# A change to a kernel

A Trainium2 kernel in raw Bass. Each change is traced through the code before it is run; then its result is given, and at the end why.

## The inputs

From the reference program:

~~~python
D_MODEL = 1024
BATCH = 1
SEQ = 1024
DEPTH = 1
HEAD_DIM = 64
NSA_HEADS = 8
NSA_KV_GROUPS = 2
NSA_HPG = NSA_HEADS // NSA_KV_GROUPS
NSA_WIDTH = NSA_HEADS * HEAD_DIM
CMP_BLOCK = 32
CMP_STRIDE = 16
SLC_BLOCK = 64
SLC_TOPK = 16
WIN = 512
FORCE_SCORE = 1.0e4
DIL_HEADS = 8
DIL_WIDTH = DIL_HEADS * HEAD_DIM
DIL_PATTERNS = ((128, 1), (512, 4), (2048, 16))
Q_BLOCK = 128
RMS_EPS = 1e-6
N_ALIBI_HEADS = NSA_HEADS + DIL_HEADS
C_NSA_Q = NSA_WIDTH
C_NSA_KV = 6 * NSA_KV_GROUPS * HEAD_DIM
C_NSA_GATE = 3 * NSA_HEADS
C_NSA_Z = NSA_WIDTH
C_DIL_QKV = 3 * DIL_WIDTH
C_DIL_Z = DIL_WIDTH
C_MERGE = 2 * D_MODEL
C_IN = C_NSA_Q + C_NSA_KV + C_NSA_GATE + C_NSA_Z + C_DIL_QKV + C_DIL_Z + C_MERGE
kernel_name = 'nsa_dilated_hybrid_block'
_drawn_inputs = setup_inputs
def setup_inputs(seed: int = 0) -> dict:
    key = jax.random.key(seed)
    ks = jax.random.split(key, 13)
    hd = HEAD_DIM
    def nrm(k, shape, scale):
        return jax.random.normal(k, shape, jnp.float32) * scale
    return {
        'x': nrm(ks[0], (BATCH, SEQ, D_MODEL), 1.0),
        'norm_g': 1.0 + nrm(ks[1], (DEPTH, D_MODEL), 0.05),
        'w_in': nrm(ks[2], (DEPTH, D_MODEL, C_IN), D_MODEL ** -0.5),
        'cmp_pos_k': nrm(ks[3], (DEPTH, CMP_BLOCK, hd), 0.1),
        'cmp_w1_k': nrm(ks[4], (DEPTH, CMP_BLOCK, hd, hd), (CMP_BLOCK * hd) ** -0.5),
        'cmp_w2_k': nrm(ks[5], (DEPTH, hd, hd), hd ** -0.5),
        'cmp_pos_v': nrm(ks[6], (DEPTH, CMP_BLOCK, hd), 0.1),
        'cmp_w1_v': nrm(ks[7], (DEPTH, CMP_BLOCK, hd, hd), (CMP_BLOCK * hd) ** -0.5),
        'cmp_w2_v': nrm(ks[8], (DEPTH, hd, hd), hd ** -0.5),
        'w_br_nsa': nrm(ks[9], (DEPTH, NSA_WIDTH, D_MODEL), NSA_WIDTH ** -0.5),
        'w_br_dil': nrm(ks[10], (DEPTH, DIL_WIDTH, D_MODEL), DIL_WIDTH ** -0.5),
        'w_out': nrm(ks[11], (DEPTH, D_MODEL, D_MODEL), D_MODEL ** -0.5),
        'final_g': 1.0 + nrm(ks[12], (D_MODEL,), 0.05),
    }
def setup_inputs(seed=0):
    import zlib
    import numpy as np
    out = dict(_drawn_inputs(seed))
    spreads = {}
    factors = {'norm_g': 3.587, 'cmp_pos_k': 8.0, 'cmp_w1_k': 3.6, 'cmp_w2_k': 3.553, 'cmp_pos_v': 5.347}
    for name, (base, spread) in spreads.items():
        noise = np.random.default_rng([zlib.crc32(name.encode()), seed]).standard_normal(out[name].shape)
        drawn = base * np.exp(spread * noise) if base else spread * noise
        out[name] = __import__('jax').numpy.asarray(drawn.astype(out[name].dtype))
    for name, factor in factors.items():
        out[name] = (out[name] * factor).astype(out[name].dtype)
    return out
~~~

## The kernel

This version passes the check below. Parts that the changes do not touch are left out, as marked.

~~~python
import concourse.bass as bass
from concourse import mybir
from contextlib import ExitStack
P = 128
D = 1024
T = 1024
NT = T // P
KT = D // P
DH = 64
NH = 8
NG = 2
HPG = NH // NG
CMP_BLOCK, CMP_STRIDE = 32, 16
NCMP = (T - CMP_BLOCK) // CMP_STRIDE + 1
# ... lines 15 to 17 left out
MROW = 96
KBR = 3
VS = 2 * DH
LOG_DEGREE = 8
NEAR = 5
NEG = -1.0e38
# ... lines 24 to 26 left out
C_GATE, C_ZN, C_DQ, C_DK, C_DV, C_ZD, C_MG = 1280, 1304, 1816, 2328, 2840, 3352, 3864
NGATE = 3 * NH
U_KSLC, U_KWIN, U_Q, U_DQ, U_DK = 0, 1, 2, 6, 10
NUNIT = 14
def program(nc, x, norm_g, w_in, pos_k, w1_k, w2_k, pos_v, w1_v, w2_v, w_br_nsa, w_br_dil, w_out, final_g,
            ident_in, masks_in, kaug_in, kaug_cmp_in, qaug_in, dil_log_in, out):
    f32, r32, b16 = mybir.dt.float32, mybir.dt.float32r, mybir.dt.bfloat16
    ALU, ACT, AX = mybir.AluOpType, mybir.ActivationFunctionType, mybir.AxisListType
    import numpy as np
    LN2 = float(np.log(2.0))
    LOG_POLY = [float(c) for c in np.polynomial.chebyshev.Chebyshev.interpolate(
        lambda u: np.log(1.5 + u), LOG_DEGREE, domain=[-0.5, 0.5]).convert(kind=np.polynomial.Polynomial).coef]
    w_in_v = w_in[0].rearrange("(k p) c -> p k c", p=P)
    x_v = x[0].rearrange("(n p) d -> n p d", p=P)
    out_v = out[0].rearrange("(n p) d -> n p d", p=P)
# ... lines 42 to 47 stand in the diff
            return ctx.enter_context(nc.sbuf_tensor(name, shape, dt))
        def sem(ctx, name):
            return ctx.enter_context(nc.semaphore(name))
        ps = top.enter_context(nc.psum_tensor("ps", [P, 4, 1024], f32))
        psf = ps[:, :, :].rearrange("p s c -> p (s c)")
        ident = sbuf(top, "ident", [P, P])
        identb = sbuf(top, "identb", [P, P], b16)
        identr = sbuf(top, "identr", [P, P], r32)
        o_nsa = sbuf(top, "o_nsa", [P, NH // 2, T])
        xh = sbuf(top, "xh", [P, KT, T], r32)
        xl = sbuf(top, "xl", [P, KT, T], r32)
        LOG_STEPS = (6, LOG_DEGREE)
        def log_step(dve, done, count, op, *args):
            if count > 0:
                dve.wait_ge(done, count)
            op(*args).then_inc(done, 1)
        def log_parts(dve, dst, src, tmp, least, done, base):
            a, b, c = tmp
            bits = mybir.dt.int32
            log_step(dve, done, base, nc.vector.tensor_scalar, a, src, least, None, ALU.max)
            log_step(dve, done, base + 1, nc.vector.tensor_scalar, b.bitcast(bits), a.bitcast(bits), 0x7FFFFF, 0x3F800000,
                     ALU.bitwise_and, ALU.bitwise_or)
            log_step(dve, done, base + 2, nc.vector.tensor_scalar, a.bitcast(bits), a.bitcast(bits), 23, None, ALU.logical_shift_right)
            log_step(dve, done, base + 3, nc.vector.tensor_scalar, dst, a.bitcast(bits), -127.0, LN2, ALU.add, ALU.mult)
            log_step(dve, done, base + 4, nc.vector.tensor_scalar, b, b, -1.5, None, ALU.add)
            log_step(dve, done, base + 5, nc.vector.tensor_scalar, c, b, LOG_POLY[LOG_DEGREE], None, ALU.mult)
        def log_polynomial(dve, dst, tmp, done, base):
            _, b, c = tmp
            for k in range(LOG_DEGREE - 1, 0, -1):
                log_step(dve, done, base + LOG_DEGREE - 1 - k, nc.vector.scalar_tensor_tensor, c, c, LOG_POLY[k], b, ALU.add, ALU.mult)
            log_step(dve, done, base + LOG_DEGREE - 1, nc.vector.scalar_tensor_tensor, dst, c, LOG_POLY[0], dst, ALU.add, ALU.add)
        scope_v = ExitStack()
        masks = sbuf(scope_v, "masks", [P, 4 * P + NT * CP + T], b16)
        m_diag, m_win, m_diag_t, m_win_t = (masks[:, i * P:(i + 1) * P] for i in range(4))
        m_cmp, m_cmp_t = masks[:, 4 * P:4 * P + NT * CP], masks[0:CP, 4 * P + NT * CP:]
        v_nsa = sbuf(scope_v, "v_nsa", [P, NT, 2, NG, VS], r32)
        lgate = sbuf(scope_v, "lgate", [P, NT, KBR, NH])
        kc = sbuf(scope_v, "kc", [P, NG, 2, CP], r32)
        vc = sbuf(scope_v, "vc", [CP, NG, VS], r32)
        scope = ExitStack()
# ... lines 88 to 93 left out
        evh = [sbuf(scope, f"evh{i}", [P, T], r32) for i in range(2)]
        evl = [sbuf(scope, f"evl{i}", [P, T], r32) for i in range(2)]
        src = sbuf(scope, "src", [P, 2, T])
# ... lines 97 to 103 left out
        gates = sbuf(scope, "gates", [P, NT, NGATE])
        lg_tmp = [sbuf(scope, f"lg_tmp{i}", [P, NT, NGATE]) for i in range(3)]
        gel = sbuf(scope, "gel", [P, 3, CP])
        xt = [srcb[:, 0:16, :].rearrange("p a b -> p (a b)"), srcb[:, 16:32, :].rearrange("p a b -> p (a b)")]
        xn = [src[:, 0, :], src[:, 1, :]]
        gb = w1bd[:, 0:8, :].rearrange("p a b -> p (a b)")
        junk = w1bd[:, 8:16, :].rearrange("p a b -> p (a b)")
        stat = sbuf(scope, "stat", [P, 4, NT])
        TU = [(C_KCMP, "src0"), (C_VCMP, "src1"), (C_KSLC, U_KSLC), (C_KWIN, U_KWIN)]
        TU += [(C_Q + P * i, U_Q + i) for i in range(4)]
        TD = [(C_DQ + P * i, U_DQ + i) for i in range(4)] + [(C_DK + P * i, U_DK + i) for i in range(4)]
# ... lines 115 to 121 stand in the diff
        for step in PLAN:
            piece0.append(a)
            use0.append(b)
            tun.append(c)
            spill.append(d)
            a += NPIECE[step[0]]
            b += NUSE[step[0]]
            c += step[0] == "t"
            d += (step[0] == "t" and not isinstance(step[2], str)) or (step[0] == "n" and step[1] == 1) * NT
# ... lines 131 to 136 stand in the diff
        s_w1 = sem(scope, "s_w1")
        s_cst = sem(scope, "s_cst")
        s_sq, s_ms, s_rt, s_ri, s_xs, s_xn = (sem(scope, n) for n in ("s_sq", "s_ms", "s_rt", "s_ri", "s_xs", "s_xn"))
        s_zero = sem(scope, "s_zero")
        s_blk = sem(scope, "s_blk")
        s_whi, s_wlo = sem(scope, "s_whi"), sem(scope, "s_wlo")
        s_mm = sem(scope, "s_mm")
        s_hi, s_lo = sem(scope, "s_hi"), sem(scope, "s_lo")
        s_sp = [sem(scope, f"s_sp{i}") for i in range(2)]
        s_kc = sem(scope, "s_kc")
        s_gel, s_tanh, s_hid = sem(scope, "s_gel"), sem(scope, "s_tanh"), sem(scope, "s_hid")
        s_pos = sem(scope, "s_pos")
        s_gate, s_log = sem(scope, "s_gate"), sem(scope, "s_log")
        block = nc.Block()
        with block:
            def words(ap):
                return ap.bitcast(f32)
            def pieces(i):
                step = PLAN[i]
# ... lines 156 to 161 left out
            def _(sp):
# ... lines 163 to 168 left out
                for i, pos in enumerate((pos_k, pos_v)):
                    for g in range(NG):
# ... lines 171 to 173 left out
                for i, step in enumerate(PLAN):
# ... lines 175 to 187 left out
            def raw_count(p):
                count = 0
                for i, step in enumerate(PLAN):
# ... lines 191 to 195 left out
            def halves(i, buf_t, buf_n, q):
                step = PLAN[i]
# ... lines 198 to 203 left out
            def _(pool):
                pool.dma_start(masks[:, :], masks_in).then_inc(s_aug, 16)
                pool.dma_start(identr[:, :], ident_in).then_inc(s_aug, 16)
                for g in range(NG):
                    pool.dma_start(kc[DH:MROW + 2 * KBR, g, 1, :], kaug_cmp_in).then_inc(s_aug, 16)
                pool.memset(w2bd[:, :, :], 0.0).then_inc(s_zero, 1)
                pool.wait_ge(s_zero, 1)
                for i, w2 in enumerate((w2_k, w2_v)):
                    for g in range(NG):
                        pool.dma_start(w2bd[g * DH:(g + 1) * DH, i, g * DH:(g + 1) * DH], w2[0]).then_inc(s_w1, 16)
                pool.wait_ge(s_xn, NT)
                pool.memset(w1bd[:, :, :], 0.0).then_inc(s_zero, 1)
                pool.wait_ge(s_zero, 2)
# ... lines 217 to 222 stand in the diff
                        pool.wait_ge(s_lo, use0[i] + 1)
                        pool.dma_start(qk_hi[step[2]], words(evh[ns % 2][:, :])).then_inc(s_sp[ns % 2], 16)
                        pool.dma_start(qk_lo[step[2]], words(evl[ns % 2][:, :])).then_inc(s_sp[ns % 2], 16)
                        ns += 1
                    if step == ("n", 1):
                        for n in range(NT):
                            pool.wait_ge(s_lo, use0[i] + n + 1)
                            pool.dma_start(v_dil[n * P:(n + 1) * P, :, 0, :],
# ... lines 231 to 234 left out
                    if step == ("c", 0):
                        pool.wait_ge(s_mm, use0[i] + 1)
                        for g in range(NG):
                            pool.dma_start(w1bd[g * DH:(g + 1) * DH, :, g * DH:(g + 1) * DH],
                                           w1_v[0].rearrange("l d e -> d l e")).then_inc(s_w1, 16)
                    if step == ("c", 1):
                        pool.wait_ge(s_lo, use0[i] + 1)
                        for g in range(NG):
                            for r in range(2):
                                pool.dma_start(words(kc[r * DH:(r + 1) * DH, g, 0, :]), words(cth[g * DH:(g + 1) * DH, :])).then_inc(s_kc, 16)
                            pool.dma_start(words(kc[0:DH, g, 1, :]), words(ctl[g * DH:(g + 1) * DH, :])).then_inc(s_kc, 16)
                pool.wait_ge(s_sp[0], 16 * ns)
# ... lines 247 to 252 stand in the diff
                nc.scalar.activation(identb[:, :], ident[:, :], ACT.Copy).then_inc(s_cst, 1)
                def sumsq(n):
                    act.wait_ge(s_x[n % 2], 16 * (n // 2 + 1))
                    if n:
                        act.wait_ge(s_sq, n)
                    nc.scalar.activation(junk, xt[n % 2], ACT.Square, accum_out=stat[:, 0, n:n + 1]).then_inc(s_sq, 1)
                    act.wait_ge(s_ms, n + 1)
                    nc.scalar.activation(stat[:, 2, n:n + 1], stat[:, 1, n:n + 1], ACT.Sqrt).then_inc(s_rt, 1)
# ... lines 261 to 267 left out
                def split(i):
                    step = PLAN[i]
                    for q in range(NPIECE[step[0]]):
                        p = piece0[i] + q
                        act.wait_ge(s_raw[p % NRAW], raw_count(p))
                        if step[0] == "t" and tun[i] >= 2:
                            before = max(j for j in range(i) if PLAN[j][0] == "t" and tun[j] == tun[i] - 2)
                            act.wait_ge(s_mm, use0[before] + 1)
                        if step == ("n", 1):
                            act.wait_ge(s_mm, use0[PLAN.index(("n", 0))] + NT)
                        s, h = halves(i, wth, wnh, q)
                        nc.scalar.activation(h, s, ACT.Copy).then_inc(s_whi, 1)
                def evict(i):
                    step = PLAN[i]
# ... lines 282 to 292 left out
                    elif step[0] == "n":
                        for n in range(NT):
                            u = use0[i] + n
                            act.wait_ge(s_mm, u + 1)
                            if step[1] == 0:
                                nc.scalar.activation(gates[:, n, 0:2 * NH], ps[:, u % 4, 256 + NH:256 + NGATE], ACT.Sigmoid).then_inc(s_gate, 1)
                                nc.scalar.activation(gates[:, n, 2 * NH:NGATE], ps[:, u % 4, 256:256 + NH], ACT.Sigmoid).then_inc(s_gate, 1)
# ... lines 300 to 305 left out
                    else:
# ... lines 307 to 316 left out
                        else:
                            nc.scalar.activation(vc[:, :, 0:DH], ps[0:DH, u % 4, 0:P].rearrange("p (g d) -> p g d", g=NG),
                                                 ACT.Copy).then_inc(s_hi, 1)
                split(0)
                for i in range(len(PLAN)):
                    if i + 1 < len(PLAN) and PLAN[i + 1][0] != "c":
# ... lines 323 to 325 left out
            def _(dve):
# ... lines 327 to 341 left out
                def split(i):
                    for q in range(NPIECE[PLAN[i][0]]):
# ... lines 344 to 348 left out
                def evict(i):
                    step = PLAN[i]
# ... lines 351 to 373 left out
                    else:
# ... lines 375 to 391 left out
                        else:
                            nc.vector.tensor_tensor(vc[:, :, DH:VS], ps[0:DH, u % 4, 0:P].rearrange("p (g d) -> p g d", g=NG),
                                                    vc[:, :, 0:DH].bitcast(f32), ALU.subtract).then_inc(s_lo, 1)
                def blocks(c):
                    if c == 1:
                        dve.wait_ge(s_mm, use0[PLAN.index(("c", 0))] + 1)
# ... lines 398 to 403 left out
                                                posT[:, c, r * CMP_STRIDE:(r + 1) * CMP_STRIDE].unsqueeze(2).to_broadcast([P, CMP_STRIDE, NCMP]),
                                                ALU.add).then_inc(s_blk, 1)
                split(0)
                for i in range(len(PLAN)):
                    if i + 1 < len(PLAN) and PLAN[i + 1][0] != "c":
                        split(i + 1)
                    if i == 1:
                        nc.vector.memset(srcb[:, :, NCMP:CP], 0.0).then_inc(s_blk, 1)
                        blocks(0)
# ... lines 413 to 422 stand in the diff
                def slot_free(u):
                    if u >= 4:
                        pe.wait_ge(s_lo, u - 3)
                for n in range(NT):
                    slot_free(n)
                    pe.wait_ge(s_xn, n + 1)
                    for k in range(KT):
                        last = nc.tensor.transpose(ps[:, n % 4, k * P:(k + 1) * P], xn[n % 2][:, k * P:(k + 1) * P], ident[:, :])
                    last.then_inc(s_mm, 1)
                pe.wait_ge(s_lo, NT)
                for i, step in enumerate(PLAN):
                    if step[0] == "t":
# ... lines 435 to 437 left out
                        for half in range(2):
                            cols = slice(half * 512, half * 512 + 512)
# ... lines 440 to 444 left out
                    elif step[0] == "n":
                        pe.wait_ge(s_wlo, piece0[i] + 4)
                        w = nwidth(step[1])
                        for n in range(NT):
                            u = use0[i] + n
                            slot_free(u)
                            rows = slice(n * P, n * P + P)
                            for k in range(KT):
                                nc.tensor.matmul(ps[:, u % 4, 0:w], xh[:, k, rows], wnh[:, k, 0:w], start=(k == 0), stop=False)
                                nc.tensor.matmul(ps[:, u % 4, 0:w], xh[:, k, rows], wnl[:, k, 0:w], start=False, stop=False)
                                last = nc.tensor.matmul(ps[:, u % 4, 0:w], xl[:, k, rows], wnh[:, k, 0:w], start=False, stop=(k == KT - 1))
# ... lines 456 to 472 left out
        def attention(kind, o_t):
            nsa = kind == "nsa"
# ... lines 475 to 478 left out
            NQB = 2
            LAG = 5
            AFTER_M = 3
            LEAD, TAIL = (3, 5) if nsa else (2, 3)
            nbr = 3 if nsa else 1
            LOG = sum(LOG_STEPS) + nsa
            SPL = 3 + nsa
            krows = MROW + 2 * nbr
            qa = [sbuf(scope, f"{kind}_qa{i}", [P, T], r32) for i in range(NQB)]
            qb = [sbuf(scope, f"{kind}_qb{i}", [P, T], r32) for i in range(NQB)]
            nk = 4 if nsa else 2
            ka = [sbuf(scope, f"{kind}_ka{i}", [P, T], r32) for i in range(nk)]
            kb = [sbuf(scope, f"{kind}_kb{i}", [P, T], r32) for i in range(nk)]
            prob = [sbuf(scope, f"{kind}_prob{i}", [P, T]) for i in range(NPR)]
            ph = [sbuf(scope, f"{kind}_ph{i}", [P, T], r32) for i in range(NHL)]
            pl = [sbuf(scope, f"{kind}_pl{i}", [P, T], r32) for i in range(NHL)]
            res = sbuf(scope, f"{kind}_res", [P, T])
            negm = sbuf(scope, f"{kind}_negm", [P, 2, NT, nbr])
            sums = sbuf(scope, f"{kind}_sums", [P, 2, NT, nbr])
            lsum = sbuf(scope, f"{kind}_lsum", [P, NT * nbr])
            lg_tmp = [sbuf(scope, f"{kind}_lg{i}", [P, NT * nbr]) for i in range(3)]
            negl = sbuf(scope, f"{kind}_negl", [P, NT, nbr])
            negl2 = sbuf(scope, f"{kind}_negl2", [P, NT, 2 * nbr], r32)
            if not nsa:
                vd = [sbuf(scope, f"dil_v{i}", [P, NT, VS], r32) for i in range(2)]
# ... lines 504 to 512 stand in the diff
            P1_ORDER = list(reversed(range(NT)))
            if nsa:
                P2_ORDER = [(2, 0), (0, 0), (0, 2)] + [(0, m) for m in range(3, NT)] + [(1, m) for m in range(4, NT)]
                P2_ORDER += [(0, 1)] + [(1, m) for m in range(4)]
            else:
                P2_ORDER = [0, 4, 5, 6, 7, 3, 2, 1]
            for h in range(NH):
                if nsa:
                    first[h] = [("p1", h, n, br) for n in P1_ORDER for br in (0, 1)]
                    second[h] = [("p2", h, m, br) for br, m in P2_ORDER]
                else:
                    first[h] = [("p1", h, n, 0) for n in P1_ORDER]
                    second[h] = [("p2", h, m, 0) for m in P2_ORDER]
            order = first[0] + [("m", 0)]
            for h in range(NH):
                a, b = second[h], first.get(h + 1, [])
                spread, done = len(a) - LEAD - TAIL, 0
                for j, item in enumerate(a):
                    order.append(item)
                    upto = len(b) * min(max(j + 1 - LEAD, 0), spread) // spread
                    order += b[done:upto]
                    done = upto
# ... lines 535 to 537 left out
            def flush(upto, keep=0):
                while len(waiting) > keep and waiting[0][1] <= upto:
                    item = waiting.pop(0)[0]
                    events.append(("v",) + item[1:])
                    if item == second[item[1]][-1]:
# ... lines 543 to 554 left out
            at = {e: i for i, e in enumerate(items)}
            p2s = [e for e in items if e[0] == "p2"]
            taken_before = {h: sum(e in at for e in events[:events.index(("e", h))]) + 1 for h in range(NH)}
# ... lines 558 to 572 left out
            def span(br, m):
                if br == 2:
                    return 0, T
                return m * P, (min(m + WIN_TILES + 1, NT) if br == 1 else NT) * P
            def columns(e):
                if e[0] == "m":
                    return 0, T
# ... lines 580 to 591 left out
                for b in range(nxt, nxt + need):
                    users[b] = i
                nxt = (nxt + need) % NBK
            def scores_at(i, rows, c0, c1):
                b, first_col = bank[i]
                return psf[rows, b * 512 + c0 - first_col:b * 512 + c1 - first_col]
            def banks(lo, hi):
                return [(c, min(c // 512 * 512 + 512, hi)) for c in sorted({lo} | {x for x in (512,) if lo < x < hi})]
            block = nc.Block()
# ... lines 601 to 613 stand in the diff
                            sp.wait_ge(s_s, at[second[h - NQB][-1]] + 1)
                        rows = slice(b * DH, (b + 1) * DH)
                        u = (U_Q if nsa else U_DQ) + h // 2
# ... lines 617 to 647 stand in the diff
                        if h:
                            pool.wait_ge(s_add, h)
                        if lows:
                            pool.wait_ge(s_lop, lows)
                        nc.gpsimd.tensor_tensor(o_t[rows, h // 2, :], o_t[rows, h // 2, :], res[rows, :], ALU.add).then_inc(s_add, 1)
                    lows = adds = 0
                    for i, e in enumerate(items):
                        for h, when in taken_before.items():
                            if when == i:
                                add(h)
                                adds += 1
                        if e[0] == "p2" and on_pool[p2_at[e]]:
                            c = p2_at[e]
                            lo, hi = span(e[3], e[2])
                            n = CP if e[3] == 2 else P
                            pool.wait_ge(s_hi, c + 1)
                            if adds:
                                pool.wait_ge(s_add, adds)
                            if lows:
                                pool.wait_ge(s_lop, lows)
# ... lines 668 to 675 stand in the diff
                    def scores(i, e):
                        if frees[i]:
                            pe.wait_ge(s_ra, frees[i])
                        if e[0] == "p1":
# ... lines 680 to 691 stand in the diff
                            kk = 2 * g + br if nsa else b
                            for c0, c1 in banks(0, k1 - k0):
                                keys = slice(k0 + c0, k0 + c1)
                                nc.tensor.matmul(scores_at(i, slice(0, P), c0, c1), q[0], ka[kk][:, keys], start=True, stop=False)
                                if nsa:
                                    marks = [(n * P - k0, n * P - k0 + P, identb[:, :], m_diag)]
                                    if br and n >= WIN_TILES:
                                        marks.append((0, P, identb[:, :], m_win))
                                    marks = [mark for mark in marks if c0 <= mark[0] < c1]
                                else:
                                    t0 = (NT - 1 - n) * P
                                    marks = [(c0, c1, identr[:, :], dlog_h[0][:, t0 + c0:t0 + c1])]
                                    x = max(c0, (n + 1 - NEAR) * P)
                                    if x < c1:
                                        y0 = t0 - (NT - NEAR) * P
                                        marks.append((x, c1, identr[:, :], dlog_l[0][:, y0 + x:y0 + c1]))
                                last = nc.tensor.matmul(scores_at(i, slice(0, P), c0, c1), q[1], kb[kk][0:DH + AUG, keys], start=False, stop=not marks)
                                for y, (x0, x1, one, mk) in enumerate(marks):
                                    last = nc.tensor.matmul(scores_at(i, slice(0, P), x0, x1), one, mk, start=False, stop=y == len(marks) - 1)
                            if nsa and br:
                                dst = scores_at(i, slice(0, P), k1 - k0, k1 - k0 + CP)
                                nc.tensor.matmul(dst, q[0], kc[:, g, 0, :], start=True, stop=False)
                                nc.tensor.matmul(dst, q[1], kc[0:DH + AUG, g, 1, :], start=False, stop=False)
                                last = nc.tensor.matmul(dst, identb[:, :], m_cmp[:, n * CP:(n + 1) * CP], start=False, stop=True)
                        elif e[0] == "m":
                            pe.wait_ge(s_spl, SPL * (e[1] + 1))
                            for n in range(NT):
                                last = nc.tensor.matmul(scores_at(i, slice(0, 2 * nbr), n * P, (n + 1) * P), negl2[:, n, :], identr[:, :], start=True, stop=True)
# ... lines 720 to 725 stand in the diff
                                k = kc[:, g, 0, :], kc[0:krows, g, 1, :]
                            else:
                                kk = 2 * g + br if nsa else b
                                k = ka[kk][:, m * P:(m + 1) * P], kb[kk][0:krows, m * P:(m + 1) * P]
                            n = CP if br == 2 else P
                            lo, hi = span(br, m)
                            for c0, c1 in banks(lo, hi):
                                nc.tensor.matmul(scores_at(i, slice(0, n), c0, c1), k[0], qa[bq][:, c0:c1], start=True, stop=False)
# ... lines 734 to 736 left out
                                elif nsa:
# ... lines 738 to 740 left out
                                else:
                                    marks.append((c0, c1, identr[:, :], dlog_h[1][:, c0 - m * P:c1 - m * P]))
                                    x = min(c1, (m + NEAR) * P)
                                    if c0 < x:
                                        marks.append((c0, x, identr[:, :], dlog_l[1][:, c0 - m * P:x - m * P]))
                                last = nc.tensor.matmul(scores_at(i, slice(0, n), c0, c1), k[1], qb[bq][0:krows, c0:c1], start=False, stop=not marks)
                                for y, (x0, x1, one, mk) in enumerate(marks):
                                    last = nc.tensor.matmul(scores_at(i, slice(0, n), x0, x1), one, mk, start=False, stop=y == len(marks) - 1)
                        last.then_inc(s_s, 1)
                    def values(e):
# ... lines 751 to 753 left out
                        start, end = e == second[h][0], e == second[h][-1]
                        if start and not nsa:
# ... lines 756 to 758 left out
                        if br == 2:
                            v, n = vc[:, h // HPG, :], CP
                        else:
                            v, n = (v_nsa[:, m, br, h // HPG, :] if nsa else vd[h % 2][:, m, :]), P
# ... lines 763 to 769 left out
                    for e in events:
                        if e[0] == "v":
                            values(("p2",) + e[1:])
                        elif e[0] != "e":
                            scores(at[e], e)
                @block.scalar
                def _(act):
                    nmax = 0
                    def take(h):
                        act.wait_ge(s_pv, p2_at[second[h][-1]] + 1)
                        if h >= 2:
                            act.wait_ge(s_add, h - 1)
                        rows = slice(h % 2 * DH, h % 2 * DH + DH)
                        for cols in (slice(0, 512), slice(512, T)):
                            nc.scalar.activation(res[rows, cols], ps[DH:P, 3, cols], ACT.Copy).then_inc(s_ev, 1)
                            nc.scalar.activation(o_t[rows, h // 2, cols], ps[0:DH, 3, cols], ACT.Copy).then_inc(s_ev, 1)
                    for i in act_order:
# ... lines 787 to 790 left out
                        if e[0] == "p1":
# ... lines 792 to 796 left out
                            for j, c0, c1 in parts:
                                nc.scalar.activation(scores_at(i, slice(0, P), c0, c1), scores_at(i, slice(0, P), c0, c1), ACT.Exp, bias=negm[:, h % 2, n, j:j + 1],
                                                     accum_out=sums[:, h % 2, n, j:j + 1]).then_inc(s_ra, 1)
                        elif e[0] == "m":
                            act.wait_ge(s_s, i + 1)
                            nc.scalar.activation(qb[e[1] % NQB][MROW:krows, :], scores_at(i, slice(0, 2 * nbr), 0, T), ACT.Copy).then_inc(s_ra, 1)
                            act.wait_ge(s_ra, reads[i])
                            act.sem_inc(s_m, 1)
                        else:
# ... lines 806 to 809 left out
                            act.wait_ge(s_s, i + 1)
# ... lines 811 to 813 left out
                            nc.scalar.activation(prob[c % NPR][0:n, lo:hi], scores_at(i, slice(0, n), lo, hi), ACT.Exp).then_inc(s_ra, 1)
                    take(NH - 1)
                @block.vector
                def _(dve):
                    def parts(c):
# ... lines 819 to 821 left out
                        dve.wait_ge(s_ra, reads[at[p2s[c]]])
# ... lines 823 to 829 left out
                    def finish(h, stage, nmax):
                        base = LOG * h + nsa
                        tmp = [t[:, :] for t in lg_tmp]
                        if stage == 0:
                            dve.wait_ge(s_ra, reads[at[first[h][-1]]])
# ... lines 835 to 837 left out
                            log_parts(dve, lsum[:, :], sums[:, h % 2, :, :].rearrange("p n b -> p (n b)"), tmp, 0.5, s_log, base)
                        elif stage == 1:
                            log_polynomial(dve, lsum[:, :], tmp, s_log, base + LOG_STEPS[0])
                        else:
                            n2 = negl2[:, :, :].rearrange("p n (b t) -> p n b t", t=2)
                            dve.wait_ge(s_log, base + sum(LOG_STEPS))
# ... lines 844 to 846 left out
                            if nsa:
                                nc.vector.tensor_tensor(negl[:, :, :], negl[:, :, :], lgate[:, :, :, h], ALU.add).then_inc(s_spl, 1)
# ... lines 849 to 855 left out
                    for e in events:
                        if e[0] == "p1":
                            _, h, n, br = e
                            i = at[e]
                            k1 = (n + 1 - (max(0, n - WIN_TILES) if br else 0)) * P
                            nm = negm[:, h % 2, n, :]
                            dve.wait_ge(s_s, i + 1)
                            if e == first[h][0] and h >= 2:
                                dve.wait_ge(s_spl, SPL * (h - 1))
                            if br and n == 0:
                                nc.vector.tensor_reduce(nm[:, 2:3], scores_at(i, slice(0, P), k1, k1 + CP), AX.X, ALU.max, negate=True).then_inc(s_log, 1)
                                dve.wait_ge(s_log, LOG * h + 1)
                                nc.vector.tensor_scalar(nm[:, 2:3], nm[:, 2:3], -FLOOR, None, ALU.min).then_inc(s_max, 1)
                            elif br:
                                nc.vector.tensor_reduce(nm[:, 2:3], scores_at(i, slice(0, P), k1, k1 + CP), AX.X, ALU.max, negate=True).then_inc(s_max, 1)
                            nc.vector.tensor_reduce(nm[:, br:br + 1], scores_at(i, slice(0, P), 0, k1), AX.X, ALU.max, negate=True).then_inc(s_max, 1)
# ... lines 872 to 876 left out
                        if finishing is not None and e[0] in ("p2", "m"):
# ... lines 878 to 881 left out
                        if e[0] == "p1" and e == first[e[1]][-1]:
                            summed, finishing = e[1], (-1 if nsa else 0)
# ... lines 884 to 886 left out
        attention("nsa", o_nsa)
        scope_v.close()
        o_d = sbuf(top, "o_d", [P, NH // 2, T])
        attention("dil", o_d)
        scope_g = ExitStack()
        gh = sbuf(scope_g, "gh", [P, 2 * NH // 2, T], r32)
        gl = sbuf(scope_g, "gl", [P, 2 * NH // 2, T], r32)
        scope = ExitStack()
# ... lines 895 to 898 left out
        zs = sbuf(scope, "zs", [P, T])
        gf = sbuf(scope, "gf", [P, T])
        s_raw = [sem(scope, f"z_raw{i}") for i in range(NRAW2)]
        s_whi, s_wlo, s_mm, s_zs, s_gf, s_gh, s_gl = (sem(scope, f"z_{n}") for n in ("whi", "wlo", "mm", "zs", "gf", "gh", "gl"))
        NZ = NH
        z_cols = [C_ZN + P * i for i in range(4)] + [C_ZD + P * i for i in range(4)]
        block = nc.Block()
        with block:
# ... lines 907 to 949 left out
            def _(pe):
                for i in range(NZ):
# ... lines 952 to 954 left out
                    for half in range(2):
                        cols = slice(half * 512, half * 512 + 512)
# ... lines 957 to 962 left out
        merged_a = sbuf(scope_g, "merged_a", [P, 4, T])
        def merged(k):
            return merged_a[:, k, :] if k < 4 else o_d[:, k - 4, :]
        scope = ExitStack()
# ... lines 967 to 970 left out
        s_raw = [sem(scope, f"m_raw{i}") for i in range(3)]
        s_whi, s_wlo, s_mm, s_sg, s_y, s_mrg = (sem(scope, f"m_{n}") for n in ("whi", "wlo", "mm", "sg", "y", "mrg"))
# ... lines 973 to 975 left out
        with block:
# ... lines 977 to 1028 left out
            def _(pe):
                def product(slot, w, ks, right_h, right_l):
                    for half in range(2):
                        cols = slice(half * 512, half * 512 + 512)
# ... lines 1033 to 1050 left out
        scope = ExitStack()
# ... lines 1052 to 1055 left out
        s_raw = [sem(scope, f"f_raw{i}") for i in range(3)]
        s_res = [sem(scope, f"f_res{i}") for i in range(2)]
        s_st = [sem(scope, f"f_st{i}") for i in range(2)]
        s_fg, s_whi, s_wlo, s_mh, s_ml, s_mm, s_h, s_sq, s_ms, s_rt, s_ri, s_fin = (sem(scope, f"f_{n}") for n in (
# ... lines 1060 to 1066 left out
        with block:
# ... lines 1068 to 1106 left out
            def _(dve):
                def msplit(n):
                    dve.wait_ge(s_mh, 2 * n + 2)
                    for i, m in enumerate((merged_a, o_d)):
                        part = slice(4 * i, 4 * i + 4)
# ... lines 1112 to 1133 left out
            def _(pe):
                for n in range(NT):
# ... lines 1136 to 1138 left out
                    for k in range(KT):
                        if n == 0:
                            pe.wait_ge(s_wlo, k + 1)
                        for half in range(2):
                            cols = slice(half * 512, half * 512 + 512)
# ... lines 1144 to 1149 left out
_INS = ['x', 'norm_g', 'w_in', 'cmp_pos_k', 'cmp_w1_k', 'cmp_w2_k', 'cmp_pos_v', 'cmp_w1_v', 'cmp_w2_v',
        'w_br_nsa', 'w_br_dil', 'w_out', 'final_g']
def constants():
# ... lines 1153 to 1156 left out
    t = np.arange(T).reshape(NT, P)
# ... lines 1158 to 1160 left out
    cmp_t = np.zeros((P, T))
    cmp_t[:CP] = cmp.reshape(T, CP).T
    masks = np.concatenate([diag, win, diag.T, win.T, cmp.transpose(1, 0, 2).reshape(P, NT * CP), cmp_t], axis=1).astype(np.float32)
# ... lines 1164 to 1168 left out
    dil_log = np.stack([np.where(n > 0, np.log(np.maximum(n, 1)), NEG).reshape(P, T) for n in (by_q, by_k)]).astype(np.float32)
    def keys(at, branch):
        local, tile = at % P, at // P
        one = (tile[None, :] == np.arange(NT)[:, None]).astype(np.float32)
        ones = np.ones((2, at.size))
        rows = np.zeros((MROW + 2 * KBR - DH, at.size))
        rows[:AUG] = np.concatenate([ones, np.stack([local, local]), one, one])
        rows[MROW - DH + 2 * branch:MROW - DH + 2 * branch + 2] = 1.0
        return rows.astype(np.float32)
# ... lines 1178 to 1181 left out
    n_all = 2 * NH
    s = (2.0 ** (-8.0 * np.arange(1, n_all + 1) / n_all)).astype(np.float32)
    tt = np.arange(T)
    rows = []
    for slope in np.concatenate([s[0::2], s[1::2]]):
        a, b = cut(-slope * (tt % P).astype(np.float32))
        c_, d = cut(np.full(T, slope))
        e, f = cut(-slope * (P * (tt[None, :] // P - np.arange(NT)[:, None])).astype(np.float32))
        rows.append(np.concatenate([a[None], b[None], c_[None], d[None], e, f, np.zeros((MROW - DH - AUG, T))]))
    return (np.eye(P, dtype=np.float32), masks, np.stack([keys(tt, 0), keys(tt, 1)]), keys(end, 2), np.stack(rows).astype(np.float32),
            np.stack(cut(dil_log)))
def kernel(**inputs):
# ... lines 1194 to 1199 left out
    given = [(name, _np.ascontiguousarray(inputs[name])) for name in _INS]
    given += list(zip(("ident", "masks", "kaug", "kaug_cmp", "qaug", "dil_log"), constants()))
    for name, a in given:
        arrays[f"in_{name}_dram"] = a
        args.append(nc.dram_tensor(f"in_{name}_dram", a.shape, _mybir.dt.from_np(a.dtype), kind="ExternalInput").ap())
    args.append(nc.dram_tensor("out_0_dram", (1, T, D), _mybir.dt.float32, kind="ExternalOutput").ap())
# ... lines 1206 to 1208 left out
~~~

## The check

Each version is built for the chip and then run in the instruction-level simulator with its race detector on. The run must end, and the outputs must be finite and agree with the reference within bounds. A version can fail by a data race, a semaphore race, a deadlock, NaN or inf, wrong values, a read of memory that it has not written, or a refusal by the build. The simulator fills memory that was never written with NaN and refuses most reads of bytes that still belong to an earlier tile.

## Change 1, to the kernel above

~~~diff
--- before.py
+++ after.py
@@ -42,6 +42,9 @@
     qk_hi = nc.dram_tensor("qk_hi", (NUNIT, P, T), f32, kind="Internal").ap()
     qk_lo = nc.dram_tensor("qk_lo", (NUNIT, P, T), f32, kind="Internal").ap()
     v_dil = nc.dram_tensor("v_dil", (T, NH, 2, DH), f32, kind="Internal").ap()
+    kaug = nc.dram_tensor("kaug", (2, MROW + 2 * KBR - DH, T), f32, kind="Internal").ap()
+    qaug = nc.dram_tensor("qaug", (2 * NH, MROW - DH, T), f32, kind="Internal").ap()
+    dil_log = nc.dram_tensor("dil_log", (2, 2, P, T), f32, kind="Internal").ap()
     top = ExitStack()
     with top:
         def sbuf(ctx, name, shape, dt=f32):
@@ -115,7 +118,7 @@
         NN = (C_VSLC, 128), (C_VWIN, 128 + NGATE)
         PLAN = [("t",) + u for u in TU[0:4]] + [("c", 0)] + [("t",) + TU[4]] + [("c", 1)] + [("t",) + TU[5]]
         PLAN += [("c", 2)] + [("t",) + TU[6]] + [("c", 3)] + [("t",) + TU[7]] + [("n", 0)]
-        PLAN += [("t",) + u for u in TD] + [("n", 1)]
+        PLAN += [("t",) + u for u in TD[:-1]] + [("n", 1), ("t",) + TD[-1]]
         NPIECE = {"t": 1, "n": 4, "c": 0}
         NUSE = {"t": 1, "n": NT, "c": 1}
         piece0, use0, tun, spill, a, b, c, d = [], [], [], [], 0, NT, 0, 0
@@ -131,6 +134,7 @@
         def nwidth(which):
             return 256 + NGATE if which == 0 else 512
         s_const = sem(scope, "s_const")
+        s_copy = sem(scope, "s_copy")
         s_aug = sem(scope, "s_aug")
         s_x = [sem(scope, f"s_x{i}") for i in range(2)]
         s_raw = [sem(scope, f"s_raw{i}") for i in range(NRAW)]
@@ -217,6 +221,8 @@
                 for g in range(NG):
                     pool.dma_start(w1bd[g * DH:(g + 1) * DH, :, g * DH:(g + 1) * DH],
                                    w1_k[0].rearrange("l d e -> d l e")).then_inc(s_w1, 16)
+                for copy, given in ((kaug, kaug_in), (qaug, qaug_in), (dil_log, dil_log_in)):
+                    pool.dma_start(copy, given).then_inc(s_copy, 16)
                 ns = 0
                 for i, step in enumerate(PLAN):
                     if step[0] == "t" and not isinstance(step[2], str):
@@ -247,6 +253,7 @@
                 pool.wait_ge(s_sp[1], 16 * ns)
                 pool.wait_ge(s_kc, 96)
                 pool.wait_ge(s_aug, 64)
+                pool.wait_ge(s_copy, 48)
             @block.scalar
             def _(act):
                 act.wait_ge(s_const, 16 * 2)
@@ -413,10 +420,11 @@
                     evict(i)
                     if PLAN[i] == ("c", 0):
                         blocks(1)
-                dve.wait_ge(s_gate, 2 * NT)
-                log, tmp = lgate[:, :, :, :].rearrange("p n b h -> p (n b h)"), [t[:, :, :].rearrange("p n c -> p (n c)") for t in lg_tmp]
-                log_parts(dve, log, gates[:, :, :].rearrange("p n c -> p (n c)"), tmp, 1e-37, s_log, 0)
-                log_polynomial(dve, log, tmp, s_log, LOG_STEPS[0])
+                    if PLAN[i] == ("n", 0):
+                        dve.wait_ge(s_gate, 2 * NT)
+                        log, tmp = lgate[:, :, :, :].rearrange("p n b h -> p (n b h)"), [t[:, :, :].rearrange("p n c -> p (n c)") for t in lg_tmp]
+                        log_parts(dve, log, gates[:, :, :].rearrange("p n c -> p (n c)"), tmp, 1e-37, s_log, 0)
+                        log_polynomial(dve, log, tmp, s_log, LOG_STEPS[0])
             @block.tensor
             def _(pe):
                 pe.wait_ge(s_const, 16 * 2)
@@ -504,9 +512,10 @@
                 dlog_h = [sbuf(scope, f"dil_logh{i}", [P, NT * P], r32) for i in range(2)]
                 dlog_l = [sbuf(scope, f"dil_logl{i}", [P, NEAR * P], r32) for i in range(2)]
             s_load = [sem(scope, f"{kind}_load{i}") for i in range(NQB)]
-            s_aug = [sem(scope, f"{kind}_aug{i}") for i in range(NQB)]
             s_vload = [sem(scope, f"{kind}_vload{i}") for i in range(2)]
-            s_k, s_kaug = sem(scope, f"{kind}_k"), sem(scope, f"{kind}_kaug")
+            s_k = [sem(scope, f"{kind}_k{i}") for i in range(2)]
+            s_dlog = [sem(scope, f"{kind}_dlog{i}") for i in range(2)]
+            s_kaug = sem(scope, f"{kind}_kaug")
             s_s, s_ra, s_hi, s_lod, s_lop, s_pv, s_max, s_log, s_spl, s_ev, s_add, s_m = (
                 sem(scope, f"{kind}_{n}") for n in ("s", "ra", "hi", "lod", "lop", "pv", "max", "log", "spl", "ev", "add", "m"))
             first, second = {}, {}
@@ -601,13 +610,12 @@
             with block:
                 @block.sync
                 def _(sp):
-                    if nsa:
-                        for g in range(NG):
-                            for br in range(2):
-                                kk, rows = 2 * g + br, slice(g * DH, (g + 1) * DH)
-                                sp.dma_start(ka[kk][0:DH, :].bitcast(f32), qk_hi[U_KSLC + br, rows, :]).then_inc(s_k, 16)
-                                sp.dma_start(ka[kk][DH:P, :].bitcast(f32), qk_hi[U_KSLC + br, rows, :]).then_inc(s_k, 16)
-                                sp.dma_start(kb[kk][0:DH, :].bitcast(f32), qk_lo[U_KSLC + br, rows, :]).then_inc(s_k, 16)
+                    def keys(i, u, rows, done, aug):
+                        sp.dma_start(ka[i][0:DH, :].bitcast(f32), qk_hi[u, rows, :]).then_inc(done, 16)
+                        sp.dma_start(ka[i][DH:P, :].bitcast(f32), qk_hi[u, rows, :]).then_inc(done, 16)
+                        sp.dma_start(kb[i][0:DH, :].bitcast(f32), qk_lo[u, rows, :]).then_inc(done, 16)
+                        if aug is not None:
+                            sp.dma_start(kb[i][DH:MROW + 2 * KBR, :].bitcast(f32), kaug[aug]).then_inc(s_kaug, 16)
                     for h in range(NH):
                         b, bq = h % 2, h % NQB
                         if h >= NQB:
@@ -617,31 +625,24 @@
                         sp.dma_start(qa[bq][0:DH, :].bitcast(f32), qk_hi[u, rows, :]).then_inc(s_load[bq], 16)
                         sp.dma_start(qb[bq][0:DH, :].bitcast(f32), qk_hi[u, rows, :]).then_inc(s_load[bq], 16)
                         sp.dma_start(qa[bq][DH:P, :].bitcast(f32), qk_lo[u, rows, :]).then_inc(s_load[bq], 16)
-                        if not nsa:
-                            u = U_DK + h // 2
-                            sp.dma_start(ka[b][0:DH, :].bitcast(f32), qk_hi[u, rows, :]).then_inc(s_load[b], 16)
-                            sp.dma_start(ka[b][DH:P, :].bitcast(f32), qk_hi[u, rows, :]).then_inc(s_load[b], 16)
-                            sp.dma_start(kb[b][0:DH, :].bitcast(f32), qk_lo[u, rows, :]).then_inc(s_load[b], 16)
+                        sp.dma_start(qb[bq][DH:MROW, :].bitcast(f32), qaug[(0 if nsa else NH) + h]).then_inc(s_load[bq], 16)
+                        if nsa:
+                            if h < NG:
+                                for br in range(2):
+                                    keys(NG * h + br, U_KSLC + br, slice(h * DH, (h + 1) * DH), s_k[h], br)
+                        else:
+                            keys(b, U_DK + h // 2, rows, s_load[b], 0 if h < 2 else None)
+                            if h == 0:
+                                for i in range(2):
+                                    first_near = (NT - NEAR) * P if i == 0 else 0
+                                    sp.dma_start(dlog_h[i][:, :].bitcast(f32), dil_log[0, i]).then_inc(s_dlog[i], 16)
+                                    sp.dma_start(dlog_l[i][:, :].bitcast(f32), dil_log[1, i, :, first_near:first_near + NEAR * P]).then_inc(s_dlog[i], 16)
                             if h >= 2:
                                 sp.wait_ge(s_pv, p2_at[second[h - 2][-1]] + 1)
                             sp.dma_start(vd[b][:, :, :].bitcast(f32),
                                          v_dil[:, h, :, :].rearrange("(n p) a c -> p n (a c)", p=P)).then_inc(s_vload[b], 16)
                 @block.gpsimd
                 def _(pool):
-                    for i in range(nk):
-                        pool.dma_start(kb[i][DH:MROW + 2 * KBR, :], kaug_in[i % 2 if nsa else 0]).then_inc(s_kaug, 16)
-                    def alibi(h):
-                        if h >= NQB:
-                            pool.wait_ge(s_s, at[second[h - NQB][-1]] + 1)
-                        pool.dma_start(qb[h % NQB][DH:MROW, :], qaug_in[(0 if nsa else NH) + h]).then_inc(s_aug[h % NQB], 16)
-                    alibi(0)
-                    if not nsa:
-                        for i in range(2):
-                            first_near = (NT - NEAR) * P if i == 0 else 0
-                            pool.dma_start(dlog_h[i][:, :], dil_log_in[0, i]).then_inc(s_kaug, 16)
-                            pool.dma_start(dlog_l[i][:, :], dil_log_in[1, i, :, first_near:first_near + NEAR * P]).then_inc(s_kaug, 16)
-                    for h in range(1, NQB):
-                        alibi(h)
                     def add(h):
                         rows = slice(h % 2 * DH, h % 2 * DH + DH)
                         pool.wait_ge(s_ev, 4 * h + 4)
@@ -668,8 +669,6 @@
                             lows += 1
                             nc.gpsimd.tensor_tensor(pl[c % NHL][0:n, lo:hi], prob[c % NPR][0:n, lo:hi],
                                                     ph[c % NHL][0:n, lo:hi].bitcast(f32), ALU.subtract).then_inc(s_lop, 1)
-                        if e == second.get(e[1], [None])[-1] and e[1] + NQB < NH:
-                            alibi(e[1] + NQB)
                     add(NH - 1)
                 @block.tensor
                 def _(pe):
@@ -680,12 +679,14 @@
                             _, h, n, br = e
                             b, bq, g = h % 2, h % NQB, h // HPG
                             if e == first[h][0]:
-                                if h == 0:
-                                    pe.wait_ge(s_kaug, 16 * (nk + (0 if nsa else 4)))
-                                    if nsa:
-                                        pe.wait_ge(s_k, 16 * 12)
-                                pe.wait_ge(s_load[bq], 16 * (3 if nsa else 6) * (h // NQB + 1))
-                                pe.wait_ge(s_aug[bq], 16 * (h // NQB + 1))
+                                pe.wait_ge(s_load[bq], 16 * (4 if nsa else 7) * (h // NQB + 1))
+                                if nsa and h % HPG == 0:
+                                    pe.wait_ge(s_k[g], 16 * 6)
+                                    pe.wait_ge(s_kaug, 32 * (g + 1))
+                                if not nsa and h < 2:
+                                    pe.wait_ge(s_kaug, 16 * (h + 1))
+                                if not nsa and h == 0:
+                                    pe.wait_ge(s_dlog[0], 32)
                             q = qa[bq][:, n * P:(n + 1) * P], qb[bq][0:DH + AUG, n * P:(n + 1) * P]
                             k0 = max(0, n - WIN_TILES) * P if br else 0
                             k1 = (n + 1) * P
@@ -720,6 +721,8 @@
                         else:
                             _, h, m, br = e
                             b, bq, g = h % 2, h % NQB, h // HPG
+                            if e == second[0][0] and not nsa:
+                                pe.wait_ge(s_dlog[1], 32)
                             if e == second[h][0]:
                                 pe.wait_ge(s_m, h + 1)
                             if br == 2:
~~~

### Trace

**1. Hunks in order.**
- Three Internal f32 DRAM tensors: `kaug` (2,38,1024), `qaug` (16,32,1024), `dil_log` (2,2,128,1024).
- `PLAN`: `("n", 1)` moves in front of the last "t" step, unit 13.
- New semaphore `s_copy`.
- Pool: three DRAM-to-DRAM copies on `s_copy`, and a closing wait for 48.
- Vector: the gate logarithm moves from after the loop to after `evict` of `("n", 0)`.
- Attention semaphores: `s_aug` goes, `s_k` becomes two, `s_dlog` (two) is new, `s_kaug` stays single.
- SP: `keys()` loads `ka`, `kb` and the `kb` rows 64 to 101. SP also loads `qb` rows 64 to 95 and `dlog_h`/`dlog_l`.
- Pool: its loads and `alibi` go.
- PE: new waits on `s_load`, `s_k`, `s_kaug`, `s_dlog`.

**2. Do the DRAM copies have the right shapes, and are they finished before use?** MROW + 2*KBR - DH = 96 + 6 - 64 = 38 rows, and the host's `keys` builds 38 rows, two branches stacked. `qaug` has 96 - 64 = 32 rows for 16 heads. `np.stack(cut(dil_log))` stacks two halves of a (2,P,T) array, giving (2,2,P,T). Three DMAs give 48, and `pool.wait_ge(s_copy, 48)` asks for the whole total, so no partial mix can meet it. That wait stands inside the first block, ahead of the attention blocks whose SP reads the copies. This closes.

**3. Does the new PLAN break the spill count?** Spilled "t" units are 2 + 4 + 8 = 14, of which 13 now come before `("n", 1)`. The n step takes spill 13 to 20 and the last t takes 21. The total is still 22. Each spill of the t form posts 32 on `s_sp[ns % 2]`, and 11 per parity gives 352 = 16 * 22, which the final waits ask for. The spill lines for `v_dil` and the buffer waits of `evict` are partly left out; the tables `spill`, `use0` and `piece0` are recomputed from PLAN.

**4. Can the weight splits deadlock after the reorder?** The split of the last t runs ahead of `evict` of `("n", 1)`. Its wait is for `use0[before] + 1`, with `before` the t step two units back, which precedes `("n", 1)` in PE order. `split` of `("n", 1)` waits for `use0[("n",0)] + NT`, eight matmul groups long issued. Neither wait depends on a later step. The raw-ring lines on SP are left out; nothing printed forms a cycle.

**5. Can the moved logarithm hang or read early?** `dve.wait_ge(s_gate, 2 * NT)` needs 16 increments, two per n from the Scalar evict of `("n", 0)`. Those need only `s_mm` for that step, and PE's `slot_free` there needs `s_lo` up to at most use0 + 4, already posted by Vector's own evict before the wait. Scalar's `split(i + 1)` precedes its evict and waits on earlier matmuls. `lg_tmp` and `lgate` are separate tensors. Each log step waits `s_log` at the count before it, from 0 upward. This closes by `wait_ge(s_gate, 2 * NT)`.

**6. Are the SP loads legal and complete?** `kb[i][DH:MROW + 2 * KBR, :].bitcast(f32)` takes 38 partitions from f32 DRAM: no cast, as HWDGE requires. `qb[bq][DH:MROW, :]` takes 32 rows. In nsa, h = 0 calls `keys(0, …, s_k[0], 0)` and `keys(1, …, 1)`. Then h = 1 calls `keys(2, …)` and `keys(3, …)` with rows 64 to 127. This matches kk = 2g + br. The `dlog_l` slices of 640 columns are those of the removed block.

**7. Are the `s_load` counts right?** nsa: three q loads plus one `qaug`, 64 per head. dil: those four plus three key loads, 7 * 16 = 112. The wait uses 4 or 7 times (h // 2 + 1). Head 2's loads on `s_load[0]` are issued only after `sp.wait_ge(s_s, at[second[0][-1]] + 1)`, so PE has passed head 0's wait by then. This also protects `qb` rows 64 to 95 against overwriting under head 0's reads, which replaces the wait that went with `alibi`. Closed.

**8. Are `s_k` and `s_dlog` sound?** `s_k[g]` gets 2 * 3 = 6 DMAs, 96, and the wait is 96: the full total of that semaphore. `s_dlog[i]` gets two DMAs, 32, and the wait is 32, for i = 0 before the first p1 and for i = 1 at `second[0][0]`. Both are full totals, so no other DMA can supply them.

**9. Can different DMAs meet the `s_kaug` wait?** In nsa, SP posts to `s_kaug` four times: `kb[0]`, `kb[1]` at h = 0 and `kb[2]`, `kb[3]` at h = 1. Between them SP has no wait: `if h >= NQB` is false for h = 1, and the `vd` branch's `if h >= 2` belongs to later heads (the condition on the `s_s` wait is at least two heads back). So four DMAs are in flight on one semaphore, which will end at 64.

PE at h = 0 does `pe.wait_ge(s_kaug, 32 * (g + 1))` = 32. The Trainium skill's DMA page says that each DMA raises its semaphore piecewise, engine by engine, that completion is not FIFO per issuing engine, and that two DMAs in flight sharing a semaphore can satisfy a count before the earlier one has landed. 38 rows against 38 rows gives k = 2 engines if 38 is the slowest dimension, so 14 of the 16 come at once from the sequencer without waiting for data. Four such DMAs give 4 * 14 = 56 before any data counts. The value 32 is met with `kb[0]` rows 64 to 101 perhaps not landed.

**10. Do the other waits before it impose the order?** PE first waits `s_load[0]` >= 64 and then `s_k[0]` >= 96. These complete the q loads and the twelve-less-six key loads of group 0, which are different DMAs; none covers the `kaug` DMA of `kb[1]`. Nothing delays the h = 1 issue until PE has passed its wait at 32. The question of step 9 stays open as a fault.

**11. The same in dil.** `keys` posts 16 at h = 0 and 16 at h = 1, again with no SP wait between. The dlog loads sit between them but are not waited for by SP. PE waits `16 * (h + 1)` = 16 for head 0, which the head 1 DMA can supply. The removed code waited once for 16 * nk + 64, or 16 * nk in nsa: the full total, where no mix could matter. The change turned that total into partial waits and split `s_k` and `s_dlog`, but not `s_kaug`.

**12. Weighing.** Shapes, counts, the reorder and the DRAM copies close. The `s_kaug` wait for 32 in nsa is the first fault met: increments of the group 1 DMAs, not ordered with that wait, can satisfy it. It implies an unordered read of `kb` by PE as well, but the ambiguous wait comes first. The forecast is a semaphore race on `nsa_kaug`. The remaining chance of a pass rests on the detector treating one queue's DMAs as ordered.

Verdict before the run: it fails with a semaphore race (chance of passing: 14 in 100).

### Result

The version failed with a semaphore race.

~~~text
SemaphoreRace: PE (I-2396) waits for semaphore $140 nsa_kaug >= 32, which can be met by SP (I-2095) (incremented it to 16), SP (I-2099) (incremented it to 32) and also by SP (I-2099) (incremented it to 32), SP (I-2107) (incremented it to 48): on hardware the wait may pass after either.
~~~

## Trying a fix

Steps 9 and 11. PE (I-2396) waits for `nsa_kaug` >= 32; SP I-2095 and I-2099 bring it there, but I-2107 takes it only to 48 and can replace I-2095's share. Each group, and each dil buffer, needs its own semaphore, awaited at its total.

~~~diff
--- before.py
+++ after.py
@@ -516,5 +516,5 @@
             s_k = [sem(scope, f"{kind}_k{i}") for i in range(2)]
             s_dlog = [sem(scope, f"{kind}_dlog{i}") for i in range(2)]
-            s_kaug = sem(scope, f"{kind}_kaug")
+            s_kaug = [sem(scope, f"{kind}_kaug{i}") for i in range(2)]
             s_s, s_ra, s_hi, s_lod, s_lop, s_pv, s_max, s_log, s_spl, s_ev, s_add, s_m = (
                 sem(scope, f"{kind}_{n}") for n in ("s", "ra", "hi", "lod", "lop", "pv", "max", "log", "spl", "ev", "add", "m"))
@@ -616,5 +616,5 @@
                         sp.dma_start(kb[i][0:DH, :].bitcast(f32), qk_lo[u, rows, :]).then_inc(done, 16)
                         if aug is not None:
-                            sp.dma_start(kb[i][DH:MROW + 2 * KBR, :].bitcast(f32), kaug[aug]).then_inc(s_kaug, 16)
+                            sp.dma_start(kb[i][DH:MROW + 2 * KBR, :].bitcast(f32), kaug[aug]).then_inc(s_kaug[i // 2 if nsa else i], 16)
                     for h in range(NH):
                         b, bq = h % 2, h % NQB
@@ -683,7 +683,7 @@
                                 if nsa and h % HPG == 0:
                                     pe.wait_ge(s_k[g], 16 * 6)
-                                    pe.wait_ge(s_kaug, 32 * (g + 1))
+                                    pe.wait_ge(s_kaug[g], 32)
                                 if not nsa and h < 2:
-                                    pe.wait_ge(s_kaug, 16 * (h + 1))
+                                    pe.wait_ge(s_kaug[h], 16)
                                 if not nsa and h == 0:
                                     pe.wait_ge(s_dlog[0], 32)
~~~

In nsa, `i // 2` sends `kb[0]` and `kb[1]` to one semaphore and `kb[2]` and `kb[3]` to the other, so each ends at 32, the value awaited. In dil each semaphore gets a single DMA and ends at 16. No other DMA can supply a share. One more semaphore per attention call is a small load. The larger risk is a fault hidden so far, likely in left-out lines on eviction or spilling after the reordered `PLAN`, though the first block came before this message. Chance of passing: 84 in 100.

The patched version passed the check.

The run confirms that with each `s_kaug` semaphore awaited at its full total the race report is gone, and that no fault on spilling or eviction shows in the check; the patched version was not run on a chip. The patch cures the fault and gives up only one more semaphore per attention call; SP issues its loads in the same order and PE waits at the same places. The dil hunk was not tested alone, so its need is not proven by a run.

## Why change 1 failed

The rule comes from the message and the Trainium skill's DMA page: completion is not FIFO per issuing engine, so DMAs in flight on one semaphore can fill a partial count. Before the change PE waited once for all that `s_kaug` would ever reach, which no mix could meet early.

A chip could be harmed too: by that page 38 rows give k = 2 if they are the slowest dimension on both sides, so three loads can post 42 before any of their own data lands, and PE could read stale rows of `kb`.

The trace in hindsight. Step 9 decided it, and step 10 rightly found that `s_load` and `s_k` count other DMAs. The result settles the doubt left in step 12, whether the detector treats DMAs of one queue as ordered: for the increments that these loads make to `nsa_kaug` it does not. The same slip in dil, found in step 11, was not reported; the patched version lacks it, with one load per semaphore. Steps 3 and 4 rested partly on left-out spill and raw-ring lines, and the patched version's pass shows no fault there.

To carry over. When one up-front wait for a semaphore's full total is split into per-group waits, check for each new count whether the increments of a later group are ordered after that wait, or after the increments that it counts. If they are ordered after neither, give each group its own semaphore, put an issuer-side wait between the groups, or keep the one wait for the full total.
